# A change to a kernel

A Trainium2 kernel in Tile for eight cores. Each change is traced through the code before it is run; then its result is given, and at the end why.

## The inputs

From the reference program:

~~~python
D_MODEL = 1024
BATCH = 1
SEQ = 512
DEPTH = 1
HEAD_DIM = 64
N_Q_HEADS = D_MODEL // HEAD_DIM
N_KV_HEADS = N_Q_HEADS // 4
D_CONV = D_MODEL
CONV_WIDTH = 3
WINDOW = 128
BLOCK = 128
D_FF = ((8 * D_MODEL // 3 + 127) // 128) * 128
EPS = 1e-6
SPLITS = [D_CONV, D_CONV, D_CONV,
          N_Q_HEADS * HEAD_DIM, N_KV_HEADS * HEAD_DIM, N_KV_HEADS * HEAD_DIM,
          D_MODEL, D_MODEL]
D_IN = sum(SPLITS)
kernel_name = "hybrid_gated_conv_swa_encoder_block"
_drawn_inputs = setup_float32
def setup_float32(seed: int = 0) -> dict:
    key = jax.random.key(0)
    ks = jax.random.split(key, 16)
    nrm = jax.random.normal
    f32 = jnp.float32
    L, D = DEPTH, D_MODEL
    return {
        "x": nrm(ks[0], (BATCH, SEQ, D), f32),
        "c": nrm(ks[1], (BATCH, D), f32),
        "w_ada": nrm(ks[2], (L, D, 6 * D), f32) * (0.5 * D ** -0.5),
        "b_ada": nrm(ks[3], (L, 6 * D), f32) * 0.01,
        "norm1_gain": 1.0 + 0.02 * nrm(ks[4], (L, D), f32),
        "w_in": nrm(ks[5], (L, D, D_IN), f32) * D ** -0.5,
        "conv_w": nrm(ks[6], (L, CONV_WIDTH, D_CONV), f32) * CONV_WIDTH ** -0.5,
        "q_gain": 1.0 + 0.02 * nrm(ks[7], (L, HEAD_DIM), f32),
        "k_gain": 1.0 + 0.02 * nrm(ks[8], (L, HEAD_DIM), f32),
        "sink": 0.5 * nrm(ks[9], (L, N_Q_HEADS), f32),
        "w_o": nrm(ks[10], (L, D, D), f32) * D ** -0.5,
        "norm2_gain": 1.0 + 0.02 * nrm(ks[11], (L, D), f32),
        "w_up": nrm(ks[12], (L, D, 2 * D_FF), f32) * D ** -0.5,
        "ffn_conv_w": nrm(ks[13], (L, CONV_WIDTH, D_FF), f32) * CONV_WIDTH ** -0.5,
        "ffn_conv_b": 0.01 * nrm(ks[14], (L, D_FF), f32),
        "w_down": nrm(ks[15], (L, D_FF, D), f32) * D_FF ** -0.5,
    }
def setup_float32(seed=0):
    import zlib
    import numpy as np
    out = dict(_drawn_inputs(seed))
    spreads = {}
    factors = {'b_ada': 4.606,
     'norm1_gain': 7.692,
     'q_gain': 200.0,
     'k_gain': 200.0,
     'sink': 8.0,
     'norm2_gain': 64.0,
     'ffn_conv_b': 200.0}
    for name, (base, spread) in spreads.items():
        noise = np.random.default_rng([zlib.crc32(name.encode()), seed]).standard_normal(out[name].shape)
        drawn = base * np.exp(spread * noise) if base else spread * noise
        out[name] = __import__('jax').numpy.asarray(drawn.astype(out[name].dtype))
    for name, factor in factors.items():
        out[name] = (out[name] * factor).astype(out[name].dtype)
    return out
def setup_inputs():
    return {k: jnp.asarray(v).astype(jnp.bfloat16) for k, v in setup_float32(0).items()}
~~~

## The kernel

This version passes the check below.

~~~python
import numpy as np
import ml_dtypes
from concourse import mybir
import concourse.bass as bass
ALL = ("core_a", "core_b", "hbm")
def input_shard_spec():
    return {
        "conv_w": (None, None, ALL),
        "sink": (None, ALL),
        "ffn_conv_w": (None, None, ALL),
        "ffn_conv_b": (None, ALL),
    }
def kernel(tc, ins, outs):
    nc = tc.nc
    bf = mybir.dt.bfloat16
    f32 = mybir.dt.float32
    A = mybir.AluOpType
    F = mybir.ActivationFunctionType
    EPS = 1e-6
    G8 = [list(range(8))]
    x, w_ada, w_in = ins["x"][0], ins["w_ada"][0], ins["w_in"][0]
    w_o, w_up, w_down = ins["w_o"][0], ins["w_up"][0], ins["w_down"][0]
    out = outs[0][0]
    q = np.arange(128)[:, None]
    j = np.arange(384)[None, :]
    dist = np.abs(q + 128 - j)
    nd = np.where(dist <= 128, -dist.astype(np.float32), np.float32(-1e32))
    sel = np.zeros((128, 128), np.float32)
    sel[0:64, 0:64] = sel[0:64, 64:128] = np.eye(64)
    cst_d = nc.inline_tensor(np.concatenate([np.eye(128, dtype=np.float32), sel, nd], 1).astype(ml_dtypes.bfloat16), name="cst")
    slopes = (2.0 ** (-8.0 * np.arange(1, 17) / 16)).astype(np.float32).reshape(8, 2)
    sl_d = nc.inline_tensor(slopes, name="slopes")
    def after(inst, dep):
        tc.add_manual_dep(inst.ins, dep.ins.name,
                          mybir.DependencyInfo(mybir.DependencyClass.Sync, mybir.DependencyReason.DATA),
                          reason="keep the DMA queues free for the exchange")
    with tc.sbuf_pool(name="sb", bufs=1) as P, tc.psum_pool(name="ps", bufs=1) as PS, \
            tc.sbuf_pool(name="wk", bufs=2) as W:
        def bank(tag, shape=(128, 512), dt=f32):
            return PS.tile(list(shape), dt, name=tag, tag=tag, bufs={"mm": 3, "sc": 2, "pT": 1, "oT": 1, "sm": 1}[tag])
        mod1 = P.tile([128, 8, 2], f32, name="mod1")
        mod2 = P.tile([128, 8, 4], f32, name="mod2")
        zr = P.tile([128, 8, 64], bf, name="zr")
        hp = [P.tile([128, 2, 8, 64], bf, name=f"hp{i}") for i in range(4)]
        r2a = P.tile([128, 8, 64], f32, name="r2a")
        actr = [P.tile([128, 8, 64], bf, name=f"actr{i}") for i in range(3)]
        fing = [P.tile([128, 8, 256], bf, name=f"fing{i}") for i in range(2)]
        bufs = [mod1, mod2, zr, r2a] + hp + actr + fing
        with tc.collective(replica_groups=G8, sems=13, shared_outs=[b[:] for b in bufs]) as cc, \
                tc.manual_schedule():
            sem = iter(cc.sems)
            def send(dst, src, how, pattern):
                s = next(sem)
                inc = cc.remote_dma_broadcast_einops(dst[:], src, remote_sem=s, **{how: pattern})
                trig = cc.last_trigger
                cc.wait_inc(s, inc, acquire=[dst[:]])
                return trig
            ld = nc.sync.dma_start
            gd = nc.gpsimd.dma_start
            xt = [P.tile([128, 1024], bf, name=f"xt{t}", tag=f"xtam{t}") for t in range(4)]
            prA = P.tile([8, 128], bf, name="prA")
            prN = P.tile([16, 128], bf, name="prN")
            prQ = P.tile([8, 128], bf, name="prQ")
            prB = P.tile([32, 128], bf, name="prB")
            cst = P.tile([128, 640], bf, name="cst_sb")
            ident, sel2, negd = cst[:, 0:128], cst[0:64, 128:256], cst[:, 256:640]
            wada1 = P.tile([128, 8, 256], bf, name="wada1")
            nc.scalar.dma_start(out=prA[0:8, :], in_=ins["c"][0].rearrange("(k p) -> k p", p=128))
            ld(out=xt[0][:], in_=x[0:128, :])
            nc.scalar.dma_start(out=cst[:, 0:256], in_=cst_d[:, 0:256])
            pid = nc.sync.partition_id()
            ld(out=prN[8:10, :], in_=ins["b_ada"][0, bass.ds(pid * 256, 256)].rearrange("(k p) -> k p", p=128))
            ld(out=wada1[:], in_=w_ada[:, bass.ds(pid * 256, 256)].rearrange("(k p) c -> p k c", p=128))
            nc.scalar.dma_start(out=prN[0:8, :], in_=ins["norm1_gain"][0].rearrange("(k p) -> k p", p=128))
            for t in range(1, 4):
                ld(out=xt[t][:], in_=x[t * 128:(t + 1) * 128, :])
            pidg = nc.gpsimd.partition_id()
            for i, nm in enumerate(("q_gain", "k_gain")):
                gd(out=prQ[i:i + 1, :].rearrange("p (h c) -> p h c", h=2), in_=ins[nm][0:1, :].unsqueeze(1).to_broadcast([1, 2, 64]))
            gd(out=prQ[2:5, :], in_=ins["conv_w"][0])
            SEC = {"q": 3072, "cc": 1024, "cu": 2048, "cb": 0, "ga": 4608, "gb": 5632}
            win = {}
            def load_win(nm):
                win[nm] = P.tile([128, 8, 128], bf, name="w_" + nm)
                return ld(out=win[nm][:], in_=w_in[:, bass.ds(pid * 128 + SEC[nm], 128)].rearrange("(k p) c -> p k c", p=128))
            load_win("q")
            ld(out=cst[:, 256:640], in_=cst_d[:, 256:640])
            nc.vector.memset(prB[:], 0.0)
            eps = P.tile([128, 1], f32, name="eps")
            nc.vector.memset(eps[:], EPS)
            ones = P.tile([128, 512], bf, name="ones")
            nc.vector.memset(ones[:], 1.0)
            oblk = P.tile([128, 128], bf, name="oblk")
            nc.vector.memset(oblk[:], 0.0)
            nc.vector.memset(oblk[0:64, 0:64], 1.0)
            nc.vector.memset(oblk[64:128, 64:128], 1.0)
            nc.scalar.preload_act_table_set("natural_log_exp_and_others")
            wps = bank("sm")
            for _ in range(7):
                nc.tensor.matmul(wps[:], lhsT=ones[:, 0:128], rhs=ones[:], start=True, stop=True)
            xT = P.tile([128, 8, 512], bf, name="xT")
            ss = P.tile([128, 8], f32, name="ss")
            rs = P.tile([128, 4], f32, name="rs")
            def squares(t):
                sq = W.tile([128, 1024], bf, name="sq")
                nc.scalar.activation(sq[:, 0:512], xt[t][:, 0:512], F.Square, accum_out=ss[:, 2 * t:2 * t + 1])
                nc.vector.tensor_tensor_reduce(sq[:, 512:1024], xt[t][:, 512:1024], xt[t][:, 512:1024], 1.0, 0.0, A.mult, A.add, ss[:, 2 * t + 1:2 * t + 2])
                nc.vector.tensor_tensor(ss[:, 2 * t:2 * t + 1], ss[:, 2 * t:2 * t + 1], ss[:, 2 * t + 1:2 * t + 2], op=A.add)
                nc.scalar.activation(rs[:, t:t + 1], ss[:, 2 * t:2 * t + 1], F.Ln, scale=1.0 / 1024, bias=eps[:])
                nc.scalar.activation(rs[:, t:t + 1], rs[:, t:t + 1], F.Exp, scale=-0.5)
            def norm(t):
                xn = W.tile([128, 1024], bf, name="xn")
                nc.vector.tensor_scalar(xn[:], xt[t][:], rs[:, t:t + 1], None, op0=A.mult)
                tp = bank("mm", (128, 8, 128), bf)
                for k in range(8):
                    nc.tensor.transpose(tp[:, k, :], xn[:, k * 128:(k + 1) * 128], ident)
                return tp
            def evac(t, tp):
                nc.vector.tensor_copy(xT[:, 0:4, t * 128:(t + 1) * 128], tp[:, 0:4, :])
                nc.scalar.copy(xT[:, 4:8, t * 128:(t + 1) * 128], tp[:, 4:8, :])
            def warm(k):
                for _ in range(k):
                    nc.tensor.matmul(wps[:], lhsT=ones[:, 0:128], rhs=ones[:], start=True, stop=True)
            prAT = P.tile([128, 18], f32, name="prAT")
            cact = P.tile([128, 8], bf, name="cact")
            pps = bank("sc", (128, 32), bf)
            nc.tensor.transpose(pps[:, 0:8], prA[:], cst[0:8, 0:8])
            pn = bank("sc", (128, 32), bf)
            nc.tensor.transpose(pn[:, 0:10], prN[0:10, :], cst[0:10, 0:10])
            squares(0)
            nc.vector.tensor_copy(prAT[:, 0:8], pps[:, 0:8])
            ce = P.tile([128, 8], f32, name="ce")
            nc.scalar.activation(ce[:], prAT[:, 0:8], F.Exp, scale=-1.0)
            nc.vector.tensor_copy(prAT[:, 8:18], pn[:, 0:10])
            nc.vector.tensor_scalar(ce[:], ce[:], 1.0, None, op0=A.add)
            nc.vector.reciprocal(ce[:], ce[:])
            nc.vector.tensor_tensor(cact[:], ce[:], prAT[:, 0:8], op=A.mult)
            tp0 = norm(0)
            evac(0, tp0)
            def matvec(wt, n, bada, name):
                ps = bank("sc")
                for jj in range(n):
                    for k in range(8):
                        nc.tensor.matmul(ps[:, jj:jj + 1], lhsT=wt[:, k, jj * 128:(jj + 1) * 128], rhs=cact[:, k:k + 1],
                                         start=(k == 0), stop=(k == 7))
                ms = P.tile([128, n], f32, name=name)
                return ms, nc.vector.tensor_tensor(ms[:], ps[:, 0:n], bada, op=A.add)
            ms1, ms1_op = matvec(wada1, 2, prAT[:, 16:18], "ms1")
            t_mod1 = send(mod1, ms1[:], "repeat", "R p f -> S p R f")
            squares(1)
            tp1 = norm(1)
            squares(2)
            evac(1, tp1)
            warm(3)
            tp2 = norm(2)
            squares(3)
            evac(2, tp2)
            warm(3)
            evac(3, norm(3))
            sinkb = P.tile([128, 2], bf, name="sinkb")
            slp = P.tile([128, 2], f32, name="slp")
            gd(out=slp[:], in_=sl_d[bass.ds(pidg, 1), :].to_broadcast([128, 2]))
            gd(out=sinkb[:], in_=ins["sink"][0:1, :].to_broadcast([128, 2]))
            gd(out=prB[0:8, :], in_=ins["norm2_gain"][0].rearrange("(k p) -> k p", p=128))
            gd(out=prB[8:12, :], in_=ins["b_ada"][0, bass.ds(pidg * 512 + 2048, 512)].rearrange("(k p) -> k p", p=128))
            for jj in range(3):
                n = 128 if jj < 2 else 96
                gd(out=prB[12 + 3 * jj:15 + 3 * jj, 0:n], in_=ins["ffn_conv_w"][0, :, 128 * jj:128 * jj + n])
            gd(out=prB[21:23, :], in_=ins["ffn_conv_b"][0, 0:256].rearrange("(k p) -> k p", p=128))
            gd(out=prB[23:24, 0:96], in_=ins["ffn_conv_b"][0:1, 256:352])
            kvo = (pid // 2) * 64
            wkv = P.tile([128, 8, 2, 64], bf, name="w_kv")
            for r in range(2):
                d = ld(out=wkv[:, :, r, :], in_=w_in[:, bass.ds(kvo + 4096 + 256 * r, 64)].rearrange("(k p) c -> p k c", p=128))
                after(d, ms1_op)
            for nm in ("gb", "cc", "cu", "ga", "cb"):
                load_win(nm)
            wada2 = P.tile([128, 8, 512], bf, name="wada2")
            ld(out=wada2[:], in_=w_ada[:, bass.ds(pid * 512 + 2048, 512)].rearrange("(k p) c -> p k c", p=128))
            xo = P.tile([64, 1024], bf, name="xo")
            ld(out=xo[:], in_=x[bass.ds(pid * 64, 64), :])
            wo = P.tile([128, 8, 1024], bf, name="wo")
            for i in range(4):
                ld(out=wo[:, 2 * i:2 * i + 2, :], in_=w_o[i * 256:(i + 1) * 256, :].rearrange("(k p) c -> p k c", p=128))
            wua = P.tile([128, 8, 352], bf, name="wua")
            wug = P.tile([128, 8, 352], bf, name="wug")
            for wt, o in ((wua, 0), (wug, 2816)):
                for i in range(2):
                    ld(out=wt[:, 4 * i:4 * i + 4, :], in_=w_up[i * 512:(i + 1) * 512, bass.ds(pid * 352 + o, 352)].rearrange("(k p) c -> p k c", p=128))
            wd = [P.tile([128, 8, 1024], bf, name=f"wd{i}") for i in range(3)]
            wdv = w_down.rearrange("(r f) c -> f r c", r=8)
            chunks = []
            def load_wd(i, gate_op):
                jj, r = i // 8, i % 8
                n = 128 if jj < 2 else 96
                d = ld(out=wd[jj][:n, r, :], in_=wdv[jj * 128:jj * 128 + n, r, :])
                if gate_op is not None:
                    after(d, gate_op)
                chunks.append(d)
            for i in range(8):
                load_wd(i, chunks[-3] if i > 2 else None)
            m1 = mod1[:].rearrange("p r j -> p (r j)")
            a1 = P.tile([128, 8], f32, name="a1")
            nc.vector.scalar_tensor_tensor(a1[:], m1[:, 8:16], 1.0, prAT[:, 8:16], op0=A.add, op1=A.mult)
            hT = xT
            for k in range(8):
                if k in (2, 5, 7):
                    nc.scalar.activation(hT[:, k, :], xT[:, k, :], F.Identity, scale=a1[:, k:k + 1], bias=m1[:, k:k + 1])
                else:
                    nc.vector.tensor_scalar(hT[:, k, :], xT[:, k, :], a1[:, k:k + 1], m1[:, k:k + 1], op0=A.mult, op1=A.add)
            def proj_mm(ps, lhs, ks=range(8)):
                for k in ks:
                    nc.tensor.matmul(ps[:], lhsT=lhs(k), rhs=hT[:, k, :], start=(k == 0), stop=(k == 7))
            def wl(nm):
                return lambda k: win[nm][:, k, :]
            ppq = bank("pT", (128, 32), bf)
            nc.tensor.transpose(ppq[:, 0:5], prQ[0:5, :], cst[0:5, 0:5])
            prQT = P.tile([128, 5], f32, name="prQT")
            nc.vector.tensor_copy(prQT[:], ppq[:, 0:5])
            cwf = prQT[:, 2:5]
            qkg = P.tile([128, 1], f32, name="qkg")
            nc.vector.scalar_tensor_tensor(qkg[:], prQT[:, 0:1], 0.125, prQT[:, 1:2], op0=A.mult, op1=A.mult)
            nsink = P.tile([128, 2], f32, name="nsink")
            nc.vector.tensor_scalar(nsink[:], sinkb[:], -1.0, None, op0=A.mult)
            bias = P.tile([128, 2, 384], f32, name="bias")
            for h in range(2):
                nc.vector.tensor_scalar(bias[:, h, :], negd, slp[:, h:h + 1], None, op0=A.mult)
            sbs = {}
            for n in range(3):
                w = 384 if n else 256
                sbs[n] = P.tile([128, 2, 385], f32, name=f"sbs{n}")
                nc.gpsimd.tensor_copy(sbs[n][:, :, w], nsink[:])
            sbs[3] = sbs[0]
            qps = bank("mm")
            proj_mm(qps, wl("q"))
            sqq = W.tile([128, 512], bf, name="sqt")
            nc.scalar.activation(sqq[:], qps[:], F.Square)
            kps = bank("mm")
            kvl = lambda k: wkv[:, k, :, :]
            proj_mm(kps, kvl, range(0, 4))
            qss = bank("sc")
            nc.tensor.matmul(qss[:], lhsT=oblk[:], rhs=sqq[:], start=True, stop=True)
            proj_mm(kps, kvl, range(4, 8))
            def rstd(pss):
                r = W.tile([128, 512], f32, name="rqk")
                nc.scalar.activation(r[:], pss[:], F.Ln, scale=1.0 / 64, bias=eps[:])
                nc.scalar.activation(r[:], r[:], F.Exp, scale=-0.5)
                return r
            rq = rstd(qss)
            qn = P.tile([128, 512], bf, name="qn")
            nc.vector.scalar_tensor_tensor(qn[:], qps[:], qkg[:], rq[:], op0=A.mult, op1=A.mult)
            sqk = W.tile([128, 512], bf, name="sqt")
            nc.scalar.activation(sqk[0:64, :], kps[0:64, :], F.Square)
            kvs = P.tile([128, 512], bf, name="kvs")
            nc.vector.tensor_copy(kvs[:], kps[:])
            gbp = bank("mm")
            proj_mm(gbp, wl("gb"), range(0, 4))
            kss = bank("sc")
            nc.tensor.matmul(kss[:], lhsT=ones[0:64, 0:128], rhs=sqk[0:64, :], start=True, stop=True)
            kd = bank("sc")
            nc.tensor.matmul(kd[:], lhsT=sel2, rhs=kvs[0:64, :], start=True, stop=True)
            vps = bank("pT", (128, 4, 64), bf)
            for t in range(4):
                nc.tensor.transpose(vps[:, t, :], kvs[64:128, t * 128:(t + 1) * 128], cst[64:128, 64:128])
            proj_mm(gbp, wl("gb"), range(4, 8))
            rk = rstd(kss)
            nc.scalar.preload_act_table(F.Tanh)
            vt = P.tile([128, 4, 64], bf, name="vt")
            nc.vector.tensor_copy(vt[:], vps[:])
            kn = P.tile([128, 512], bf, name="kn")
            nc.vector.tensor_tensor(kn[:], kd[:], rk[:], op=A.mult)
            st = {}
            def scores(n):
                k0, k1 = max(0, n - 1), min(3, n + 1)
                nk = k1 - k0 + 1
                w = nk * 128
                off = (k0 - (n - 1)) * 128
                m = W.tile([128, 2], f32, name="m")
                den = W.tile([128, 2], f32, name="den")
                p = W.tile([128, 2, 386], bf, name="p")
                for h in range(2):
                    sc = bank("sc")
                    nc.tensor.matmul(sc[:, 0:w], lhsT=qn[64 * h:64 * h + 64, n * 128:(n + 1) * 128],
                                     rhs=kn[64 * h:64 * h + 64, k0 * 128:k0 * 128 + w], start=True, stop=True)
                    nc.vector.tensor_tensor_reduce(sbs[n][:, h, 0:w], sc[:, 0:w], bias[:, h, off:off + w], -1.0,
                                                   nsink[:, h:h + 1], A.add, A.min, m[:, h:h + 1])
                for h in range(2):
                    nc.scalar.activation(p[:, h, 0:w + 1], sbs[n][:, h, 0:w + 1], F.Exp, scale=-1.0, bias=m[:, h:h + 1], accum_out=den[:, h:h + 1])
                st[n] = (k0, nk, p, den)
            def pscale(n):
                k0, nk, p, den = st[n]
                nc.vector.reciprocal(den[:], den[:])
                for h in range(2):
                    nc.vector.tensor_scalar(p[:, h, 0:nk * 128], p[:, h, 0:nk * 128], den[:, h:h + 1], None, op0=A.mult)
            def ptrans(n):
                k0, nk, p, den = st[n]
                pT = bank("pT", (128, 2, 3, 128), bf)
                pTs = W.tile([128, 2, 3, 128], bf, name="pTs")
                for h in range(2):
                    for kb in range(nk):
                        nc.tensor.transpose(pT[:, h, kb, :], p[:, h, kb * 128:(kb + 1) * 128], ident)
                nc.scalar.copy(pTs[:, :, 0:nk, :], pT[:, :, 0:nk, :])
                st[n] = (k0, nk, pTs)
            z = P.tile([128, 512], bf, name="z")
            z1 = P.tile([128, 512], f32, name="z1")
            z2 = P.tile([128, 512], f32, name="z2")
            tb = P.tile([128, 512], f32, name="tb")
            def pv(n):
                k0, nk, pTs = st[n]
                oT = bank("oT", (128, 128))
                for h in range(2):
                    for kb in range(nk):
                        nc.tensor.matmul(oT[64 * h:64 * h + 64, :], lhsT=vt[:, k0 + kb, :],
                                         rhs=pTs[:, h, kb, :], start=(kb == 0), stop=(kb == nk - 1))
                st[n] = oT
            def gate(n):
                sl = slice(n * 128, (n + 1) * 128)
                nc.vector.scalar_tensor_tensor(z2[:, sl], tb[:, sl], 1.0, st[n][:], op0=A.add, op1=A.mult)
            nc.scalar.activation(tb[:], gbp[:], F.Tanh, scale=0.5)
            ccp = bank("mm")
            proj_mm(ccp, wl("cc"), range(0, 4))
            scores(0)
            proj_mm(ccp, wl("cc"), range(4, 8))
            ccs = P.tile([128, 512], f32, name="ccs")
            nc.scalar.copy(ccs[:], ccp[:])
            cup = bank("mm")
            proj_mm(cup, wl("cu"), range(0, 3))
            scores(1)
            pscale(0)
            proj_mm(cup, wl("cu"), range(3, 5))
            ptrans(0)
            proj_mm(cup, wl("cu"), range(5, 8))
            u = P.tile([128, 512], f32, name="u")
            nc.vector.tensor_tensor(u[:], cup[:], ccs[:], op=A.mult)
            cv = P.tile([128, 512], f32, name="cv")
            nc.scalar.activation(cv[:], u[:], F.Copy, scale=cwf[:, 1:2])
            pv(0)
            pscale(1)
            gap = bank("mm")
            proj_mm(gap, wl("ga"), range(0, 3))
            scores(2)
            ptrans(1)
            gate(0)
            proj_mm(gap, wl("ga"), range(3, 8))
            ta = P.tile([128, 512], f32, name="ta")
            nc.scalar.activation(ta[:], gap[:], F.Tanh, scale=0.5)
            nc.vector.scalar_tensor_tensor(cv[:, 1:512], u[:, 0:511], cwf[:, 0:1], cv[:, 1:512], op0=A.mult, op1=A.add)
            ppb = bank("sm", (128, 32), bf)
            nc.tensor.transpose(ppb[:, 0:24], prB[0:24, :], cst[0:24, 0:24])
            cbp = bank("mm")
            pv(1)
            gate(1)
            pscale(2)
            scores(3)
            proj_mm(cbp, wl("cb"), range(0, 4))
            ptrans(2)
            nc.vector.scalar_tensor_tensor(cv[:, 0:511], u[:, 1:512], cwf[:, 2:3], cv[:, 0:511], op0=A.mult, op1=A.add)
            proj_mm(cbp, wl("cb"), range(4, 8))
            pv(2)
            gate(2)
            wv_ = P.tile([128, 512], f32, name="wv_", tag="ccs")
            nc.vector.scalar_tensor_tensor(wv_[:], ta[:], 1.0, cv[:], op0=A.add, op1=A.mult)
            pscale(3)
            ptrans(3)
            nc.vector.tensor_tensor(z1[:], cbp[:], wv_[:], op=A.mult)
            prBT = P.tile([128, 24], f32, name="prBT")
            nc.scalar.copy(prBT[:], ppb[:, 0:24])
            g2n = prBT[:, 0:8]
            fcw = lambda n, tap, jj: prBT[0:n, 12 + 3 * jj + tap:13 + 3 * jj + tap]
            fcb = lambda n, jj: prBT[0:n, 21 + jj:22 + jj]
            ms2, _ = matvec(wada2, 4, prBT[:, 8:12], "ms2")
            t_m2 = send(mod2, ms2[:], "repeat", "R p f -> S p R f")
            pv(3)
            nc.vector.tensor_tensor(z[:, 0:384], z1[:, 0:384], z2[:, 0:384], op=A.add)
            gate(3)
            nc.vector.tensor_tensor(z[:, 384:512], z1[:, 384:512], z2[:, 384:512], op=A.add)
            t_z = send(zr, z[:].rearrange("p (s t) -> p s t", s=8), "rearrange", "R p S t -> S p R t")
            xop = bank("mm", (128, 8, 64), bf)
            for k in range(8):
                nc.tensor.transpose(xop[:, k, :], xo[:, k * 128:(k + 1) * 128], cst[0:64, 0:64])
            nc.scalar.preload_act_table_set("natural_log_exp_and_others")
            m2 = mod2[:].rearrange("p r j -> p (r j)")
            xoT = P.tile([128, 8, 64], f32, name="xoT", tag="w_q")
            nc.scalar.copy(xoT[:], xop[:])
            g1h = P.tile([128, 8], f32, name="g1h")
            nc.vector.tensor_scalar(g1h[:], m2[:, 0:8], 0.5, None, op0=A.mult)
            a2 = P.tile([128, 8], f32, name="a2")
            nc.vector.scalar_tensor_tensor(a2[:], m2[:, 16:24], 1.0, g2n, op0=A.add, op1=A.mult)
            g1a = P.tile([128, 8], f32, name="g1a")
            nc.vector.tensor_tensor(g1a[:], g1h[:], a2[:], op=A.mult)
            xoa = P.tile([128, 8, 64], f32, name="xoa", tag="w_kv")
            nc.vector.tensor_tensor(xoa[:], xoT[:], a2[:].unsqueeze(2).to_broadcast([128, 8, 64]), op=A.mult)
            sh2 = P.tile([128, 8], bf, name="sh2")
            nc.vector.tensor_copy(sh2[:], m2[:, 8:16])
            for i in range(8, 12):
                load_wd(i, t_z)
            NB = [128, 128, 96]
            x1 = P.tile([128, 8, 64], f32, name="x1", tag="w_gb")
            sq1 = P.tile([128, 8, 64], bf, name="sq1")
            yg = [P.tile([128, 2, 64], f32, name=f"yg{i}") for i in range(4)]
            t_h = []
            for i in range(4):
                yp = bank("mm", (128, 2, 64))
                for b in range(2):
                    for r in range(8):
                        nc.tensor.matmul(yp[:, b, :], lhsT=wo[:, r, (2 * i + b) * 128:(2 * i + b + 1) * 128], rhs=zr[:, r, :],
                                         start=(r == 0), stop=(r == 7))
                hs = P.tile([128, 2, 64], bf, name=f"hs{i}")
                for b in range(2):
                    c = 2 * i + b
                    nc.vector.scalar_tensor_tensor(hs[:, b, :], yp[:, b, :], g1a[:, c:c + 1], xoa[:, c, :], op0=A.mult, op1=A.add)
                t_h.append(send(hp[i], hs[:], "repeat", "R p k t -> S p k R t"))
                for b in range(2):
                    c = 2 * i + b
                    nc.scalar.activation(yg[i][:, b, :], yp[:, b, :], F.Identity, scale=g1h[:, c:c + 1])
            for i in range(4):
                nc.vector.tensor_tensor(x1[:, 2 * i:2 * i + 2, :], yg[i][:], xoT[:, 2 * i:2 * i + 2, :], op=A.add)
                nc.scalar.activation(sq1[:, 2 * i:2 * i + 2, :], x1[:, 2 * i:2 * i + 2, :], F.Square)
            for i in range(12, 24):
                load_wd(i, t_h[3] if i < 15 else chunks[-3])
            shp = bank("sm")
            for gi, wt in ((0, wua), (1, wug)):
                for jj in range(3):
                    n = NB[jj]
                    for k in range(8):
                        nc.tensor.matmul(shp[0:n, gi * 3 + jj:gi * 3 + jj + 1], lhsT=wt[:, k, jj * 128:jj * 128 + n], rhs=sh2[:, k:k + 1],
                                         start=(k == 0), stop=(k == 7))
            shb = P.tile([128, 6], f32, name="shb")
            for c0, c1, n in ((0, 2, 128), (2, 3, 96), (3, 5, 128), (5, 6, 96)):
                nc.vector.tensor_copy(shb[0:n, c0:c1], shp[0:n, c0:c1])
            bt = P.tile([128, 3], f32, name="bt")
            am = [P.tile([128, 514], f32, name=f"am{jj}", tag=f"xtam{jj}") for jj in range(3)]
            for jj in range(3):
                n = NB[jj]
                nc.vector.tensor_tensor(bt[0:n, jj:jj + 1], fcw(n, 0, jj), fcw(n, 1, jj), op=A.add)
                nc.vector.tensor_tensor(bt[0:n, jj:jj + 1], bt[0:n, jj:jj + 1], fcw(n, 2, jj), op=A.add)
                nc.vector.tensor_tensor(bt[0:n, jj:jj + 1], bt[0:n, jj:jj + 1], shb[0:n, jj:jj + 1], op=A.mult)
                nc.vector.tensor_tensor(bt[0:n, jj:jj + 1], bt[0:n, jj:jj + 1], fcb(n, jj), op=A.add)
                nc.vector.tensor_scalar(am[jj][0:n, 0:1], shb[0:n, jj:jj + 1], -1.0, None, op0=A.mult)
                nc.vector.tensor_scalar(am[jj][0:n, 513:514], shb[0:n, jj:jj + 1], -1.0, None, op0=A.mult)
            def up_mm(ps, wt, jj, ks):
                n = NB[jj]
                for k in ks:
                    nc.tensor.matmul(ps[0:n, :], lhsT=wt[:, k, jj * 128:jj * 128 + n], rhs=hp[k // 2][:, k % 2, :, :],
                                     start=(k == 0), stop=(k == 7))
            r2f = r2a[:].rearrange("p r t -> p (r t)")
            gl, at = {}, {}
            def a_mul(ps, jj):
                n = NB[jj]
                nc.vector.tensor_tensor(am[jj][0:n, 1:513], ps[0:n, :], r2f[0:n, :], op=A.mult)
            def a_post(jj):
                n = NB[jj]
                at = W.tile([128, 512], f32, name="at", tag="sq")
                nc.scalar.activation(at[0:n, :], am[jj][0:n, 1:513], F.Identity, scale=fcw(n, 1, jj), bias=bt[0:n, jj:jj + 1])
                t2 = W.tile([128, 512], f32, name="t2", tag="xn")
                nc.scalar.activation(t2[0:n, :], am[jj][0:n, 2:514], F.Copy, scale=fcw(n, 2, jj))
                nc.gpsimd.tensor_tensor(at[0:n, :], at[0:n, :], t2[0:n, :], op=A.add)
                nc.vector.scalar_tensor_tensor(at[0:n, :], am[jj][0:n, 0:512], fcw(n, 0, jj), at[0:n, :], op0=A.mult, op1=A.add)
                gl[jj] = P.tile([128, 512], f32, name=f"gl{jj}", tag=("u", "cv", "tb")[jj])
                nc.scalar.activation(gl[jj][0:n, :], at[0:n, :], F.Gelu_apprx_tanh)
            act = [P.tile([128, 512], bf, name=f"act{i}") for i in range(3)]
            nc.gpsimd.memset(act[2][96:128, :], 0.0)
            def g_post(ps, jj):
                n = NB[jj]
                gm = W.tile([128, 512], f32, name="gm", tag="rqk")
                nc.vector.tensor_tensor(gm[0:n, :], ps[0:n, :], r2f[0:n, :], op=A.mult)
                nc.vector.scalar_tensor_tensor(act[jj][0:n, :], gm[0:n, :], shb[0:n, 3 + jj:4 + jj], gl[jj][0:n, :], op0=A.add, op1=A.mult)
                return send(actr[jj], act[jj][:].rearrange("p (s t) -> p s t", s=8), "rearrange", "R p S t -> S p R t")
            ap = [bank("mm") for _ in range(3)]
            ssp = bank("oT")
            for i in range(4):
                for jj in range(3):
                    up_mm(ap[jj], wua, jj, (2 * i, 2 * i + 1))
                if i == 1:
                    for b in range(8):
                        nc.tensor.matmul(ssp[:, 0:64], lhsT=ones[:, 0:128], rhs=sq1[:, b, :], start=(b == 0), stop=(b == 7))
                    r2 = P.tile([128, 64], f32, name="r2")
                    nc.scalar.activation(r2[:], ssp[:, 0:64], F.Ln, scale=1.0 / 1024, bias=eps[:])
                    nc.scalar.activation(r2[:], r2[:], F.Exp, scale=-0.5)
                    send(r2a, r2[:], "repeat", "R p t -> S p R t")
                    nc.scalar.preload_act_table(F.Gelu_apprx_tanh)
            a_mul(ap[0], 0)
            a_mul(ap[1], 1)
            a_post(0)
            a_mul(ap[2], 2)
            a_post(1)
            g0, g1 = bank("sc"), bank("sc")
            up_mm(g0, wug, 0, range(8))
            g_post(g0, 0)
            a_post(2)
            up_mm(g1, wug, 1, range(8))
            g_post(g1, 1)
            g2p = bank("mm")
            up_mm(g2p, wug, 2, range(8))
            g_post(g2p, 2)
            def down(tag, hf, jj):
                ps = bank(tag, (128, 4, 64))
                n = NB[jj]
                for b in range(4):
                    c = 4 * hf + b
                    for r in range(8):
                        nc.tensor.matmul(ps[:, b, :], lhsT=wd[jj][0:n, r, c * 128:(c + 1) * 128], rhs=actr[jj][0:n, r, :],
                                         start=(r == 0), stop=(r == 7))
                return ps
            def down_add(ps, hf, dst, slot=(0, 1, 2, 3)):
                for b in range(4):
                    c = 4 * hf + b
                    nc.vector.scalar_tensor_tensor(dst[:, slot[b], :], ps[:, b, :], m2[:, 24 + c:25 + c], x1[:, c, :], op0=A.mult, op1=A.add)
            def finish(ps, hf):
                x2 = P.tile([128, 4, 64], bf, name=f"x2_{hf}")
                down_add(ps, hf, x2, (0, 2, 1, 3))
                fp = bank("pT", (128, 2, 128), bf)
                for i in range(2):
                    nc.tensor.transpose(fp[:, i, :], x2[:, 2 * i:2 * i + 2, :], ident)
                fin = P.tile([128, 256], bf, name=f"fin{hf}")
                nc.vector.tensor_copy(fin[:], fp[:].rearrange("p i c -> p (i c)"))
                send(fing[hf], fin[:], "repeat", "R p f -> S p R f")
                for b in range(2):
                    eng = nc.sync if b == 0 else nc.scalar
                    c0 = hf * 512 + b * 256
                    eng.dma_start(out=out[:, c0:c0 + 256].rearrange("(r t) c -> t r c", r=8), in_=fing[hf][b * 64:(b + 1) * 64, :, :])
            for jj in range(2):
                d0, d1 = down("mm", 0, jj), down("mm", 1, jj)
                down_add(d0, 0, x1[:, 0:4, :])
                down_add(d1, 1, x1[:, 4:8, :])
            e0 = down("oT", 0, 2)
            e1 = down("sm", 1, 2)
            finish(e0, 0)
            finish(e1, 1)
~~~

## The check

Each version is built for the chip and then run in the instruction-level simulator with its race detector on. The run must end, and the outputs must be finite and agree with the reference within bounds. A version can fail by a data race, a semaphore race, a deadlock, NaN or inf, wrong values, a read of memory that it has not written, or a refusal by the build. The simulator fills memory that was never written with NaN and refuses most reads of bytes that still belong to an earlier tile. Tile gives a tile its slot at its first write; tiles of one tag take their slots in the order in which the code first writes them, while other ready work may be reordered; a deadlock over slots is found when the kernel is built.

## Change 1, to the kernel above

~~~diff
--- before.py
+++ after.py
@@ -102,10 +102,14 @@
             ss = P.tile([128, 8], f32, name="ss")
             rs = P.tile([128, 4], f32, name="rs")
             def squares(t):
+                ssq(t)
+                rstd1(t)
+            def ssq(t):
                 sq = W.tile([128, 1024], bf, name="sq")
                 nc.scalar.activation(sq[:, 0:512], xt[t][:, 0:512], F.Square, accum_out=ss[:, 2 * t:2 * t + 1])
                 nc.vector.tensor_tensor_reduce(sq[:, 512:1024], xt[t][:, 512:1024], xt[t][:, 512:1024], 1.0, 0.0, A.mult, A.add, ss[:, 2 * t + 1:2 * t + 2])
                 nc.vector.tensor_tensor(ss[:, 2 * t:2 * t + 1], ss[:, 2 * t:2 * t + 1], ss[:, 2 * t + 1:2 * t + 2], op=A.add)
+            def rstd1(t):
                 nc.scalar.activation(rs[:, t:t + 1], ss[:, 2 * t:2 * t + 1], F.Ln, scale=1.0 / 1024, bias=eps[:])
                 nc.scalar.activation(rs[:, t:t + 1], rs[:, t:t + 1], F.Exp, scale=-0.5)
             def norm(t):
@@ -119,6 +123,7 @@
                 nc.vector.tensor_copy(xT[:, 0:4, t * 128:(t + 1) * 128], tp[:, 0:4, :])
                 nc.scalar.copy(xT[:, 4:8, t * 128:(t + 1) * 128], tp[:, 4:8, :])
             def warm(k):
+                wps = bank("sm")
                 for _ in range(k):
                     nc.tensor.matmul(wps[:], lhsT=ones[:, 0:128], rhs=ones[:], start=True, stop=True)
             prAT = P.tile([128, 18], f32, name="prAT")
@@ -135,8 +140,6 @@
             nc.vector.tensor_scalar(ce[:], ce[:], 1.0, None, op0=A.add)
             nc.vector.reciprocal(ce[:], ce[:])
             nc.vector.tensor_tensor(cact[:], ce[:], prAT[:, 0:8], op=A.mult)
-            tp0 = norm(0)
-            evac(0, tp0)
             def matvec(wt, n, bada, name):
                 ps = bank("sc")
                 for jj in range(n):
@@ -145,18 +148,24 @@
                                          start=(k == 0), stop=(k == 7))
                 ms = P.tile([128, n], f32, name=name)
                 return ms, nc.vector.tensor_tensor(ms[:], ps[:, 0:n], bada, op=A.add)
+            tp0 = norm(0)
             ms1, ms1_op = matvec(wada1, 2, prAT[:, 16:18], "ms1")
             t_mod1 = send(mod1, ms1[:], "repeat", "R p f -> S p R f")
-            squares(1)
+            ssq(1)
+            evac(0, tp0)
+            rstd1(1)
+            ssq(2)
             tp1 = norm(1)
-            squares(2)
+            rstd1(2)
+            ssq(3)
             evac(1, tp1)
+            tp2 = norm(2)
             warm(3)
-            tp2 = norm(2)
-            squares(3)
+            rstd1(3)
             evac(2, tp2)
+            tp3 = norm(3)
+            evac(3, tp3)
             warm(3)
-            evac(3, norm(3))
             sinkb = P.tile([128, 2], bf, name="sinkb")
             slp = P.tile([128, 2], f32, name="slp")
             gd(out=slp[:], in_=sl_d[bass.ds(pidg, 1), :].to_broadcast([128, 2]))
@@ -197,14 +206,14 @@
                 if gate_op is not None:
                     after(d, gate_op)
                 chunks.append(d)
-            for i in range(8):
+            for i in range(6):
                 load_wd(i, chunks[-3] if i > 2 else None)
             m1 = mod1[:].rearrange("p r j -> p (r j)")
             a1 = P.tile([128, 8], f32, name="a1")
             nc.vector.scalar_tensor_tensor(a1[:], m1[:, 8:16], 1.0, prAT[:, 8:16], op0=A.add, op1=A.mult)
             hT = xT
             for k in range(8):
-                if k in (2, 5, 7):
+                if k in (2, 5):
                     nc.scalar.activation(hT[:, k, :], xT[:, k, :], F.Identity, scale=a1[:, k:k + 1], bias=m1[:, k:k + 1])
                 else:
                     nc.vector.tensor_scalar(hT[:, k, :], xT[:, k, :], a1[:, k:k + 1], m1[:, k:k + 1], op0=A.mult, op1=A.add)
@@ -318,67 +327,68 @@
                 nc.vector.scalar_tensor_tensor(z2[:, sl], tb[:, sl], 1.0, st[n][:], op0=A.add, op1=A.mult)
             nc.scalar.activation(tb[:], gbp[:], F.Tanh, scale=0.5)
             ccp = bank("mm")
-            proj_mm(ccp, wl("cc"), range(0, 4))
+            proj_mm(ccp, wl("cc"), range(0, 2))
             scores(0)
-            proj_mm(ccp, wl("cc"), range(4, 8))
+            proj_mm(ccp, wl("cc"), range(2, 6))
+            scores(1)
+            proj_mm(ccp, wl("cc"), range(6, 8))
+            pscale(0)
             ccs = P.tile([128, 512], f32, name="ccs")
             nc.scalar.copy(ccs[:], ccp[:])
             cup = bank("mm")
-            proj_mm(cup, wl("cu"), range(0, 3))
-            scores(1)
-            pscale(0)
-            proj_mm(cup, wl("cu"), range(3, 5))
+            proj_mm(cup, wl("cu"), range(0, 4))
+            scores(2)
             ptrans(0)
-            proj_mm(cup, wl("cu"), range(5, 8))
+            proj_mm(cup, wl("cu"), range(4, 8))
+            pscale(1)
+            pv(0)
+            gate(0)
+            ppb = bank("sm", (128, 32), bf)
+            nc.tensor.transpose(ppb[:, 0:24], prB[0:24, :], cst[0:24, 0:24])
+            prBT = P.tile([128, 24], f32, name="prBT")
+            nc.vector.tensor_copy(prBT[:], ppb[:, 0:24])
+            g2n = prBT[:, 0:8]
+            fcw = lambda n, tap, jj: prBT[0:n, 12 + 3 * jj + tap:13 + 3 * jj + tap]
+            fcb = lambda n, jj: prBT[0:n, 21 + jj:22 + jj]
+            gap = bank("mm")
+            proj_mm(gap, wl("ga"), range(0, 2))
+            scores(3)
+            ptrans(1)
             u = P.tile([128, 512], f32, name="u")
             nc.vector.tensor_tensor(u[:], cup[:], ccs[:], op=A.mult)
             cv = P.tile([128, 512], f32, name="cv")
             nc.scalar.activation(cv[:], u[:], F.Copy, scale=cwf[:, 1:2])
-            pv(0)
-            pscale(1)
-            gap = bank("mm")
-            proj_mm(gap, wl("ga"), range(0, 3))
-            scores(2)
-            ptrans(1)
-            gate(0)
-            proj_mm(gap, wl("ga"), range(3, 8))
+            pscale(2)
+            proj_mm(gap, wl("ga"), range(2, 6))
+            pv(1)
+            gate(1)
+            ptrans(2)
+            proj_mm(gap, wl("ga"), range(6, 8))
+            nc.vector.scalar_tensor_tensor(cv[:, 1:512], u[:, 0:511], cwf[:, 0:1], cv[:, 1:512], op0=A.mult, op1=A.add)
+            pscale(3)
+            cbp = bank("mm")
+            proj_mm(cbp, wl("cb"), range(0, 3))
+            ptrans(3)
             ta = P.tile([128, 512], f32, name="ta")
             nc.scalar.activation(ta[:], gap[:], F.Tanh, scale=0.5)
-            nc.vector.scalar_tensor_tensor(cv[:, 1:512], u[:, 0:511], cwf[:, 0:1], cv[:, 1:512], op0=A.mult, op1=A.add)
-            ppb = bank("sm", (128, 32), bf)
-            nc.tensor.transpose(ppb[:, 0:24], prB[0:24, :], cst[0:24, 0:24])
-            cbp = bank("mm")
-            pv(1)
-            gate(1)
-            pscale(2)
-            scores(3)
-            proj_mm(cbp, wl("cb"), range(0, 4))
-            ptrans(2)
-            nc.vector.scalar_tensor_tensor(cv[:, 0:511], u[:, 1:512], cwf[:, 2:3], cv[:, 0:511], op0=A.mult, op1=A.add)
-            proj_mm(cbp, wl("cb"), range(4, 8))
             pv(2)
             gate(2)
+            nc.vector.scalar_tensor_tensor(cv[:, 0:511], u[:, 1:512], cwf[:, 2:3], cv[:, 0:511], op0=A.mult, op1=A.add)
+            proj_mm(cbp, wl("cb"), range(3, 8))
+            pv(3)
             wv_ = P.tile([128, 512], f32, name="wv_", tag="ccs")
             nc.vector.scalar_tensor_tensor(wv_[:], ta[:], 1.0, cv[:], op0=A.add, op1=A.mult)
-            pscale(3)
-            ptrans(3)
+            gate(3)
             nc.vector.tensor_tensor(z1[:], cbp[:], wv_[:], op=A.mult)
-            prBT = P.tile([128, 24], f32, name="prBT")
-            nc.scalar.copy(prBT[:], ppb[:, 0:24])
-            g2n = prBT[:, 0:8]
-            fcw = lambda n, tap, jj: prBT[0:n, 12 + 3 * jj + tap:13 + 3 * jj + tap]
-            fcb = lambda n, jj: prBT[0:n, 21 + jj:22 + jj]
+            nc.vector.tensor_tensor(z[:], z1[:], z2[:], op=A.add)
             ms2, _ = matvec(wada2, 4, prBT[:, 8:12], "ms2")
+            t_z = send(zr, z[:].rearrange("p (s t) -> p s t", s=8), "rearrange", "R p S t -> S p R t")
             t_m2 = send(mod2, ms2[:], "repeat", "R p f -> S p R f")
-            pv(3)
-            nc.vector.tensor_tensor(z[:, 0:384], z1[:, 0:384], z2[:, 0:384], op=A.add)
-            gate(3)
-            nc.vector.tensor_tensor(z[:, 384:512], z1[:, 384:512], z2[:, 384:512], op=A.add)
-            t_z = send(zr, z[:].rearrange("p (s t) -> p s t", s=8), "rearrange", "R p S t -> S p R t")
             xop = bank("mm", (128, 8, 64), bf)
             for k in range(8):
                 nc.tensor.transpose(xop[:, k, :], xo[:, k * 128:(k + 1) * 128], cst[0:64, 0:64])
             nc.scalar.preload_act_table_set("natural_log_exp_and_others")
+            warm(5)
             m2 = mod2[:].rearrange("p r j -> p (r j)")
             xoT = P.tile([128, 8, 64], f32, name="xoT", tag="w_q")
             nc.scalar.copy(xoT[:], xop[:])
@@ -392,7 +402,7 @@
             nc.vector.tensor_tensor(xoa[:], xoT[:], a2[:].unsqueeze(2).to_broadcast([128, 8, 64]), op=A.mult)
             sh2 = P.tile([128, 8], bf, name="sh2")
             nc.vector.tensor_copy(sh2[:], m2[:, 8:16])
-            for i in range(8, 12):
+            for i in range(6, 8):
                 load_wd(i, t_z)
             NB = [128, 128, 96]
             x1 = P.tile([128, 8, 64], f32, name="x1", tag="w_gb")
@@ -416,8 +426,48 @@
             for i in range(4):
                 nc.vector.tensor_tensor(x1[:, 2 * i:2 * i + 2, :], yg[i][:], xoT[:, 2 * i:2 * i + 2, :], op=A.add)
                 nc.scalar.activation(sq1[:, 2 * i:2 * i + 2, :], x1[:, 2 * i:2 * i + 2, :], F.Square)
-            for i in range(12, 24):
-                load_wd(i, t_h[3] if i < 15 else chunks[-3])
+            for i in range(8, 24):
+                load_wd(i, t_h[3] if i < 11 else chunks[-3])
+            ssp = bank("oT")
+            warm(3)
+            for b in range(8):
+                nc.tensor.matmul(ssp[:, 0:64], lhsT=ones[:, 0:128], rhs=sq1[:, b, :], start=(b == 0), stop=(b == 7))
+            r2 = P.tile([128, 64], f32, name="r2")
+            nc.scalar.activation(r2[:], ssp[:, 0:64], F.Ln, scale=1.0 / 1024, bias=eps[:])
+            nc.scalar.activation(r2[:], r2[:], F.Exp, scale=-0.5)
+            send(r2a, r2[:], "repeat", "R p t -> S p R t")
+            nc.scalar.preload_act_table(F.Gelu_apprx_tanh)
+            def up_mm(ps, wt, jj, ks):
+                n = NB[jj]
+                for k in ks:
+                    nc.tensor.matmul(ps[0:n, :], lhsT=wt[:, k, jj * 128:jj * 128 + n], rhs=hp[k // 2][:, k % 2, :, :],
+                                     start=(k == 0), stop=(k == 7))
+            r2f = r2a[:].rearrange("p r t -> p (r t)")
+            gl, at = {}, {}
+            def a_mul(ps, jj):
+                n = NB[jj]
+                nc.vector.tensor_tensor(am[jj][0:n, 1:513], ps[0:n, :], r2f[0:n, :], op=A.mult)
+            ats, t2s = {}, {}
+            def a_tap(jj):
+                n = NB[jj]
+                ats[jj] = P.tile([128, 512], f32, name=f"at{jj}", tag=("z1", "z2", "ta")[jj])
+                t2s[jj] = P.tile([128, 512], f32, name=f"t2{jj}", tag=("w_cc", "w_cu", "w_ga")[jj])
+                nc.scalar.activation(ats[jj][0:n, :], am[jj][0:n, 1:513], F.Identity, scale=fcw(n, 1, jj), bias=bt[0:n, jj:jj + 1])
+                nc.scalar.activation(t2s[jj][0:n, :], am[jj][0:n, 2:514], F.Copy, scale=fcw(n, 2, jj))
+                nc.gpsimd.tensor_tensor(ats[jj][0:n, :], ats[jj][0:n, :], t2s[jj][0:n, :], op=A.add)
+            def a_gelu(jj):
+                n = NB[jj]
+                nc.vector.scalar_tensor_tensor(ats[jj][0:n, :], am[jj][0:n, 0:512], fcw(n, 0, jj), ats[jj][0:n, :], op0=A.mult, op1=A.add)
+                gl[jj] = P.tile([128, 512], f32, name=f"gl{jj}", tag=("u", "cv", "tb")[jj])
+                nc.scalar.activation(gl[jj][0:n, :], ats[jj][0:n, :], F.Gelu_apprx_tanh)
+            act = [P.tile([128, 512], bf, name=f"act{i}") for i in range(3)]
+            nc.gpsimd.memset(act[2][96:128, :], 0.0)
+            def g_post(ps, jj):
+                n = NB[jj]
+                gm = W.tile([128, 512], f32, name="gm", tag="rqk")
+                nc.vector.tensor_tensor(gm[0:n, :], ps[0:n, :], r2f[0:n, :], op=A.mult)
+                nc.vector.scalar_tensor_tensor(act[jj][0:n, :], gm[0:n, :], shb[0:n, 3 + jj:4 + jj], gl[jj][0:n, :], op0=A.add, op1=A.mult)
+                return send(actr[jj], act[jj][:].rearrange("p (s t) -> p s t", s=8), "rearrange", "R p S t -> S p R t")
             shp = bank("sm")
             for gi, wt in ((0, wua), (1, wug)):
                 for jj in range(3):
@@ -438,56 +488,20 @@
                 nc.vector.tensor_tensor(bt[0:n, jj:jj + 1], bt[0:n, jj:jj + 1], fcb(n, jj), op=A.add)
                 nc.vector.tensor_scalar(am[jj][0:n, 0:1], shb[0:n, jj:jj + 1], -1.0, None, op0=A.mult)
                 nc.vector.tensor_scalar(am[jj][0:n, 513:514], shb[0:n, jj:jj + 1], -1.0, None, op0=A.mult)
-            def up_mm(ps, wt, jj, ks):
-                n = NB[jj]
-                for k in ks:
-                    nc.tensor.matmul(ps[0:n, :], lhsT=wt[:, k, jj * 128:jj * 128 + n], rhs=hp[k // 2][:, k % 2, :, :],
-                                     start=(k == 0), stop=(k == 7))
-            r2f = r2a[:].rearrange("p r t -> p (r t)")
-            gl, at = {}, {}
-            def a_mul(ps, jj):
-                n = NB[jj]
-                nc.vector.tensor_tensor(am[jj][0:n, 1:513], ps[0:n, :], r2f[0:n, :], op=A.mult)
-            def a_post(jj):
-                n = NB[jj]
-                at = W.tile([128, 512], f32, name="at", tag="sq")
-                nc.scalar.activation(at[0:n, :], am[jj][0:n, 1:513], F.Identity, scale=fcw(n, 1, jj), bias=bt[0:n, jj:jj + 1])
-                t2 = W.tile([128, 512], f32, name="t2", tag="xn")
-                nc.scalar.activation(t2[0:n, :], am[jj][0:n, 2:514], F.Copy, scale=fcw(n, 2, jj))
-                nc.gpsimd.tensor_tensor(at[0:n, :], at[0:n, :], t2[0:n, :], op=A.add)
-                nc.vector.scalar_tensor_tensor(at[0:n, :], am[jj][0:n, 0:512], fcw(n, 0, jj), at[0:n, :], op0=A.mult, op1=A.add)
-                gl[jj] = P.tile([128, 512], f32, name=f"gl{jj}", tag=("u", "cv", "tb")[jj])
-                nc.scalar.activation(gl[jj][0:n, :], at[0:n, :], F.Gelu_apprx_tanh)
-            act = [P.tile([128, 512], bf, name=f"act{i}") for i in range(3)]
-            nc.gpsimd.memset(act[2][96:128, :], 0.0)
-            def g_post(ps, jj):
-                n = NB[jj]
-                gm = W.tile([128, 512], f32, name="gm", tag="rqk")
-                nc.vector.tensor_tensor(gm[0:n, :], ps[0:n, :], r2f[0:n, :], op=A.mult)
-                nc.vector.scalar_tensor_tensor(act[jj][0:n, :], gm[0:n, :], shb[0:n, 3 + jj:4 + jj], gl[jj][0:n, :], op0=A.add, op1=A.mult)
-                return send(actr[jj], act[jj][:].rearrange("p (s t) -> p s t", s=8), "rearrange", "R p S t -> S p R t")
+            warm(3)
             ap = [bank("mm") for _ in range(3)]
-            ssp = bank("oT")
             for i in range(4):
                 for jj in range(3):
                     up_mm(ap[jj], wua, jj, (2 * i, 2 * i + 1))
-                if i == 1:
-                    for b in range(8):
-                        nc.tensor.matmul(ssp[:, 0:64], lhsT=ones[:, 0:128], rhs=sq1[:, b, :], start=(b == 0), stop=(b == 7))
-                    r2 = P.tile([128, 64], f32, name="r2")
-                    nc.scalar.activation(r2[:], ssp[:, 0:64], F.Ln, scale=1.0 / 1024, bias=eps[:])
-                    nc.scalar.activation(r2[:], r2[:], F.Exp, scale=-0.5)
-                    send(r2a, r2[:], "repeat", "R p t -> S p R t")
-                    nc.scalar.preload_act_table(F.Gelu_apprx_tanh)
-            a_mul(ap[0], 0)
-            a_mul(ap[1], 1)
-            a_post(0)
-            a_mul(ap[2], 2)
-            a_post(1)
+            for jj in range(3):
+                a_mul(ap[jj], jj)
+            for jj in range(3):
+                a_tap(jj)
+            for jj in range(3):
+                a_gelu(jj)
             g0, g1 = bank("sc"), bank("sc")
             up_mm(g0, wug, 0, range(8))
             g_post(g0, 0)
-            a_post(2)
             up_mm(g1, wug, 1, range(8))
             g_post(g1, 1)
             g2p = bank("mm")
~~~

### Trace

1. Hunks in order.
   - `squares` is split into `ssq` and `rstd1`; both touch `sq`, `ss` and `rs`.
   - `warm` allocates its own `wps = bank("sm")` (tag `sm`, one slot).
   - Prologue: `evac(0)` moves after the mod1 send; `ssq`/`rstd1`/`norm`/`evac` interleave (tags `mm`, `xn`, `sq`).
   - `load_wd` splits 8/4/12 become 6/2/16, and hT chunk k=7 goes from Scalar to Vector.
   - Attention is reordered (tags `sc`, `pT`, `oT`, `mm`, W tiles `p`, `den`, `m`, `pTs`). `ppb`/`prBT` move earlier and the copy moves to Vector. `z` becomes one add. `t_z` precedes `t_m2`. `warm(5)` is added.
   - `ssp`, `r2`, the r2a send and the Gelu preload move ahead of the up projection. `a_post` becomes `a_tap` and `a_gelu`, with tiles on tags `z1`,`z2`,`ta` and `w_cc`,`w_cu`,`w_ga`. More `warm(3)` calls appear.

2. Is each `rs` column written before its reader? `rstd1(1)` precedes `tp1 = norm(1)`, `rstd1(2)` precedes `tp2 = norm(2)`, and `rstd1(3)` precedes `tp3 = norm(3)`. Each `rstd1(t)` follows its own `ssq(t)`, and `squares(0)` calls both after their definitions. Tag `mm` has three slots: tp0, tp1, tp2, and tp3 takes tp0's, whose reader `evac(0)` is earlier. `xn` and `sq` have two slots, and their old accesses are earlier too. All of xT is written by `evac(3, tp3)` before hT.

3. Tag `sm`, one slot, in write order: outer `wps`, warm, warm, `ppb`, warm(5), warm(3), `shp`, warm(3), `e1`. Could a newcomer wait on a later reader? `ppb` is read by `nc.vector.tensor_copy(prBT[:], ppb[:, 0:24])`, which comes before warm(5). `shp` is read by the four `shb` copies, which come before the last warm(3). The warm tiles have no reader. Each warm matmul has start and stop, so it overwrites; `shp` also starts each column's group with `start=(k == 0)`, and its groups run one after another. The slot chain is acyclic.

4. The W tile `p` has two slots. Write order is p0 (`scores(0)`), p1, p2, p3. The new code has `scores(2)` before `ptrans(0)`, and `ptrans(0)` is the last reader of p0. So the Exp that first writes p2 needs the slot that p0 still holds at that line. Is this a deadlock?
   - Exp(2) on Scalar waits for p0's release, meaning the transposes `nc.tensor.transpose(pT[:, h, kb, :], p[:, h, ...], ident)` of block 0 on TensorE.
   - Those transposes need `pscale(0)` on Vector, which lies before `scores(2)`, and the `pT` slot, freed by the `vt` copy of `vps`.
   - On TensorE only cup k=0..3 and the two score matmuls of block 2 stand before them. Those need the `sc` slots, which the Vector reductions of `scores(1)` free. None needs Exp(2).
   - The Scalar copy of pT into pTs is behind Exp(2), but the transposes do not need it.
   The wait edge runs Scalar to TensorE to earlier Vector work, with no return edge. With no such cycle, the way left to a build deadlock here is a builder that admits nothing past a held instruction in global order; Tile keeps order among first writes of one tag and, under `tc.manual_schedule()`, each engine's written order, and lets ready work on other engines go ahead. The transposes are such work.

5. The same inversion recurs at `scores(3)`, which precedes `ptrans(1)`; p3 needs p1. `pscale(1)` is done earlier in code, `pT` of block 0 is copied by the Scalar instruction ahead of Exp(3), and TensorE reaches `ptrans(1)` after the block-3 scores. That copy stands after Exp(2), which step 4 resolved. No cycle forms here either.

6. The other W tiles. m2 takes m0's slot; m0's last reader is Exp(0). den2 takes den0's, whose last reader is `pscale(0)`, earlier. den3 takes den1's, read by `pscale(1)`, earlier than `scores(3)`. pTs(2) takes pTs(0)'s, read by `pv(0)`, earlier than `ptrans(2)`. pTs(3) takes pTs(1)'s, read by `pv(1)`, earlier than `ptrans(3)`. `sbs[3] = sbs[0]` is overwritten by `scores(3)` after Exp(0); both blocks are 256 wide, so the sink column at 256 serves both.

7. Does `st[n]` hold the right thing each time? Every n runs scores, pscale, ptrans, pv, gate in that order. For n=1: `pscale(1)`, `ptrans(1)`, `pv(1)`, `gate(1)`. For n=3: `pscale(3)`, `ptrans(3)`, `pv(3)`, `gate(3)`. The unpacked tuples match. `oT` has one slot: each `pv(n+1)` follows `gate(n)` in code, and `ssp` follows `gate(3)`.

8. Split projections: ccp 0–2, 2–6, 6–8; cup 0–4, 4–8; gap 0–2, 2–6, 6–8; cbp 0–3, 3–8. Each covers k=0..7 once. The Trainium skill's PSUM page warns that one group's `first_mm` clears another's bits within a shared bank and quadrant; score, transpose and pv tiles interleaved here sit in other banks. `mm` rotation: ccp is freed by the `ccs` copy before cbp, gbp by the tanh into `tb` before gap, and cup by `u` before xop.

9. Convolution and z: `cv` is filled by Copy, then both shifted adds, then `wv_`; `ta` is written after gap k=7 and before `wv_`. `ccs` is read by `u` before `wv_` takes its tag. `z` adds full z1 and z2 after `gate(3)`. Values are unchanged.

10. Sends: mod1, zr, mod2, four hp, r2a, three actr, two fing make 13, matching `sems=13`. Every core runs the same order, so swapping zr and mod2 only swaps their semaphores consistently. Each destination is written once. z needs nothing from mod2, and ms2 nothing from zr. The instruction behind `wait_inc` is not printed, but every trigger's data come from work ahead of it, so peers are never asked to wait first.

11. `prBT` on Vector reads bf16 PSUM and writes fp32 SBUF; a narrow read there is legal by the Trainium skill's PSUM page. prB is memset and loaded earlier by the `gd` lines. `bias` and `fcw` readers follow.

12. The FFN. `ats` are fp32 [128, 512] = 2048 bytes, equal to z1, z2 and ta; `t2s` are 2048 bytes, equal to bf16 [8,128] in `w_cc`, `w_cu`, `w_ga`. All old readers (the `z` add, `wv_`, projections) are earlier. For jj=2 rows 0..95 of `ats` and `t2s` are written and read throughout; the send reads all 128 rows of `act[2]`, whose rows 96..127 the memset writes. The GpSimd add has only SBUF operands. `gl` on `u`,`cv`,`tb`: last readers are `cv`, `wv_` and the gates. The closures name `am`, `bt`, `shb`, all assigned before the first call.

13. Activation tables: `r2` uses Ln and Exp before the Gelu preload; after it come only Identity, Copy and Gelu. `ssp` reads all eight chunks of `sq1`, written in the preceding loop. `load_wd` runs 6 + 2 + 16 = 24 chunks; `t_h[3]` gates 8, 9, 10 and `chunks[-3]` always exists. Scalar and Vector together still cover k=0..7 of hT.

14. Weighing: the riskiest new access is the Exp write into p2 (and p3) while p0 (p1) still awaits its transposes. It is closed by the TensorE order, score matmuls then `ptrans(0)`, none of which depends on that Exp. The residual risk is a build that orders globally, giving a slot deadlock. Nothing else changes values, writers or semaphore counts. The forecast is a pass.

Verdict before the run: it passes the check (chance of passing: 77 in 100).

### Result

The version passed the check.

## Why change 1 passed

A near version deadlocked:

~~~text
concourse.bass_interp.DeadlockException: Deadlock detected!
Tile sm_496 (needed by I-497, InstMatmult from kernel.py::346) is waiting for a slot of tag 'sm' (without tag= or offset=, a tile's tag is its name) of pool 'ps' (bufs=1); all of that tag's slots are held by sm_160.
If the tiles on a line above must be live at the same time, raise bufs= for their tag or give some of them another tag.
Core 0, ins I-499, InstTensorCopy from kernel.py::348 deadlocked waiting for instruction I-497, InstMatmult from kernel.py::346 to complete in instruction I-499
[cut]
~~~

From that version to this one:

~~~diff
--- before.py
+++ after.py
@@ -124,4 +124,5 @@
                 nc.scalar.copy(xT[:, 4:8, t * 128:(t + 1) * 128], tp[:, 4:8, :])
             def warm(k):
+                wps = bank("sm")
                 for _ in range(k):
                     nc.tensor.matmul(wps[:], lhsT=ones[:, 0:128], rhs=ones[:], start=True, stop=True)
~~~

Tag `sm` has one slot (`"sm": 1`). `ppb` must take it after the prologue's warm matmuls, while the change adds `warm(5)` and two `warm(3)` calls after `ppb`. The line that keeps this right is `wps = bank("sm")` inside `warm`: each call writes its own tile, so the outer `wps` has no access after its first 7 matmuls, and its slot passes to the next tile in code order.

The near version lacks only that line, so every `warm` writes the outer tile. `warm(5)` is then an access of that tile later than `ppb`, so the slot stays held, while `ppb` comes first and waits for it. The message fits: `sm_496` waits for a slot of tag `sm` held by `sm_160`. Counted from the hunk headers, less the missing line, kernel.py::346 is the `nc.tensor.transpose(ppb[:, 0:24], ...)` and kernel.py::348 the `nc.vector.tensor_copy(prBT[:], ppb[:, 0:24])`, so `sm_496` is `ppb`. The only `sm` tile written before it there is the outer `wps`, so `sm_160` is that tile.

The rule is that a tile keeps its slot until its last access. It comes from the Tile rule that a release depends on all accessors, and from the message. In the kernel before the change both `warm(3)` calls stood before `ppb`, so the shared tile was already dead there.

The other `sm` tiles are freed in time: `ppb` by the `prBT` copy, `shp` by the `shb` copies.

On a chip. No chip run of this version is shown, and a pass in the simulator leaves that open.

The trace in hindsight. The forecast was right. Step 3 decided it: it lists each `warm` as its own tile and puts `ppb` before `warm(5)`, although it does not say the shared `wps` would have failed. Step 14 ranks the `p` slot as riskiest.

Step 11, "`bias` and `fcw` readers follow", is false for `bias`: `scores(0)`, `scores(1)` and `scores(2)` read it before the `prBT` copy, and it is built from `negd` and `slp`. Step 14, "Nothing else changes values, writers", is false on writers: `hT` chunk 7 and `prBT` move from Scalar to Vector. Step 1, "both touch `sq`, `ss` and `rs`", is false as worded: `ssq` touches `sq` and `ss`, and `rstd1` touches `ss` and `rs`; nothing in the forecast rested on it.

Steps 4 and 14 left open a build that orders globally; the pass settles that for this kernel. Step 10 noted unprinted `wait_inc` behaviour.

To carry over. When calls that write a shared scratch tile are added after another tile of its one-slot tag, check that each call allocates its own tile, since a later access keeps the slot held.
